# Transformer block: convolution and pooling branches, gated feed-forward, per-layer embedding gate

A Trainium2 kernel in raw Bass, and a series of changes to it. Each change is traced through the code, then its result is given.

The sync engine streams weights into two raw slots; ScalarE copies each unit to a high part, VectorE subtracts to get the low part, and TensorE forms three products per 128-row chunk into one of four PSUM banks. Semaphores such as `lo_ready`, `units_done` and `tiles_taken` pass units and tiles between the engines, and `At` expresses their counts as a constant plus a multiple of the loop register. VectorE scales the finished tiles and, in the gaps, runs a 31-tap convolution over the eight chunks of `a_conv` with two alternating partial sums, `conv_acc` and `sq[:, 1]`. Many of its own dependent operations go through the tally `op`, which counts increments of one semaphore and waits for them in `settle`. Inside hardware loops `enter` and `leave` tie that count to the iteration, and `leave` asserts that one iteration adds exactly `per`.

## The inputs

The reference program's inputs, by name, type and shape:

~~~text
x: float32 [1, 512, 2048]
p: float32 [1, 1, 512, 256]
mix_pre_g: float32 [2048]
w_in: float32 [2048, 7168]
conv_a_w: float32 [31, 1024]
conv_a_b: float32 [1024]
ln_a_g: float32 [1024]
ln_a_b: float32 [1024]
w_a_out: float32 [1024, 2048]
pool_w: float32 [4, 256, 256]
pool_scale: float32 [1024]
w_b_out: float32 [1024, 2048]
w_o: float32 [2048, 2048]
mix_post_g: float32 [2048]
ffn_pre_g: float32 [2048]
w_up: float32 [2048, 11264]
conv_f_w: float32 [3, 11264]
conv_f_b: float32 [11264]
w_down: float32 [5632, 2048]
ffn_post_g: float32 [2048]
w_ple: float32 [256, 2048]
w_ple_gate: float32 [2048, 2048]
ple_post_g: float32 [2048]
~~~

## The kernel

This version passes the check below. Parts that the changes do not touch are left out, as marked.

~~~python
from contextlib import ExitStack
import numpy as np
import concourse.bass as bass
from concourse import mybir
F32 = mybir.dt.float32
F32R = mybir.dt.float32r
ALU = mybir.AluOpType
ACT = mybir.ActivationFunctionType
P = 128
TOK = 512
BLK = TOK // P
D = 2048
DC = D // P
H = D // 2
HC = H // P
FF = 5632
FC = FF // P
CONV_W = 31
PAD = CONV_W - 1
WINDOWS = (2, 4, 8, 16)
PGD = H // len(WINDOWS)
PPAD = 16
FTAPS = 3
PLE = 256
PLEC = PLE // P
EPS = 1e-6
GRP = 4
NGRP = FC // GRP
UNIT = 8 * P
RAW, SLOTS, BANKS = 2, 4, 4
U_A = 0
U_B = U_A + 4 * HC
U_P = U_B + 2 * HC
U_M1 = U_P + 2
U_M2 = U_M1 + 3 * DC
U_O = U_M2 + 3 * DC
U_F = U_O + 2 * DC
U_L = U_F + 4 * FC + 8 * NGRP
U_G = U_L + 4
U_END = U_G + 2 * DC
T_A = DC
T_B = T_A + 2 * HC
T_P = T_B + HC
T_M1 = T_P + HC
T_M2 = T_M1 + 2 * DC
T_O = T_M2 + 2 * DC
T_F = T_O + DC
T_G = T_F + 2 * FC + DC * NGRP
Q_LN, Q_O, Q_X2, Q_F, Q_E = 0, HC, HC + DC, HC + 2 * DC, HC + 3 * DC
S_LN, S_X2, S_F, S_E = 0, HC, HC + DC, HC + 2 * DC
G_A, G_M1, G_M2, G_G = 0, HC, HC + DC, HC + 2 * DC
C_MIXPRE, C_MIXPOST, C_FFNPRE, C_FFNPOST, C_PLEPOST = 0, DC, 2 * DC, 3 * DC, 4 * DC
C_CAB = 5 * DC
C_LNG = C_CAB + HC
C_LNB = C_LNG + HC
C_PSC = C_LNB + HC
C_CAW = C_PSC + HC
C_CFB = C_CAW + CONV_W * HC
C_CFW = C_CFB + 2 * FC
C_ALL = C_CFW + FTAPS * 2 * FC
class At:
    def __init__(self, c, i=None, k=0):
        self.c, self.i, self.k = c, i, k
    def __add__(self, n):
        return At(self.c + n, self.i, self.k)
    def value(self):
        return self.c if self.i is None or self.k == 0 else self.i * self.k + self.c
    def slot(self, n):
        assert self.k % n == 0
        return self.c % n
    def raw_count(self):
        assert self.k % RAW == 0
        return At(16 * (self.c // RAW + 1), self.i, 16 * self.k // RAW)
class Tally:
    def __init__(self, eng, sem):
        self.eng, self.sem, self.at = eng, sem, At(0)
    def __call__(self, ins):
        ins.then_inc(self.sem, 1)
        self.at = self.at + 1
    def settle(self, but=0):
        self.eng.wait_ge(self.sem, (self.at + -but).value())
    def enter(self, i, per):
        self.base, self.at = self.at.c, At(self.at.c, i, per)
    def leave(self, n, per):
        assert self.at.c - self.base == per, f"the loop adds {self.at.c - self.base}, not {per}"
        self.at = At(self.base + n * per)
def build(nc, x, p, mix_pre_g, w_in, conv_a_w, conv_a_b, ln_a_g, ln_a_b, w_a_out, pool_w, pool_scale, w_b_out,
          w_o, mix_post_g, ffn_pre_g, w_up, conv_f_w, conv_f_b, w_down, ffn_post_g, w_ple, w_ple_gate,
          ple_post_g, out):
    xt_dram = nc.dram_tensor("xt_dram", (P, DC, TOK), F32, kind="Internal").ap()
    x2_dram = nc.dram_tensor("x2_dram", (P, DC, TOK), F32, kind="Internal").ap()
    ctx = ExitStack()
    with ctx:
        sem = lambda name: ctx.enter_context(nc.semaphore(name))
        cursor = [16512]
        def region(nbytes):
            at = cursor[0]
            cursor[0] += (nbytes + 63) // 64 * 64
            return at
        def place(name, shape, dt, offset):
            return nc.alloc_sbuf_tensor_at(name, shape, dt, offset=offset)
        FULL = DC * TOK * 4
        r_raw, r_whi, r_wlo = region(RAW * UNIT * 4), region(SLOTS * UNIT * 4), region(SLOTS * UNIT * 4)
        r1, r2, r3, r4 = region(FULL), region(FULL), region(FULL), region(FULL)
        r5 = region(HC * (PAD + TOK) * 4)
        w_raw = place("w_raw", [P, RAW, UNIT], F32, r_raw)
        w_hi = place("w_hi", [P, SLOTS, UNIT], F32R, r_whi)
        w_lo = place("w_lo", [P, SLOTS, UNIT], F32R, r_wlo)
        xg_hi = place("xg_hi", [P, DC, TOK], F32R, r1)
        xg_lo = place("xg_lo", [P, DC, TOK], F32R, r2)
        x2_back = place("x2_back", [P, DC, TOK], F32, r1)
        x3_hi = place("x3_hi", [P, DC, TOK], F32R, r2)
        y_nat = place("y_nat", [P, 2, BLK, TOK], F32, r2)
        xt = place("xt", [P, DC, TOK], F32, r3)
        pooled_hi = place("pooled_hi", [P, HC, TOK], F32R, r3)
        pooled_lo = place("pooled_lo", [P, HC, TOK], F32R, r3 + FULL // 2)
        merged = place("merged", [P, DC, TOK], F32, r3)
        x2 = place("x2", [P, DC, TOK], F32, r3)
        f_acc = place("f_acc", [P, DC, TOK], F32, r3)
        x3_lo = place("x3_lo", [P, DC, TOK], F32R, r3)
        x_nat = place("x_nat", [P, BLK, D], F32, r4)
        mixed_hi = place("mixed_hi", [P, HC, TOK], F32R, r4)
        mixed_lo = place("mixed_lo", [P, HC, TOK], F32R, r4 + FULL // 2)
        a_hi = place("a_hi", [P, HC, TOK], F32R, r4)
        a_lo = place("a_lo", [P, HC, TOK], F32R, r4 + FULL // 2)
        og = place("og", [P, DC, TOK], F32, r4)
# ... lines 127 to 133 left out
        pool_f = place("pool_f", [P, TOK], F32, r_pool + 12 * (PPAD + TOK))
        a_conv = place("a_conv", [P, HC, PAD + TOK], F32, r5)
        up_gate = place("up_gate", [P, 2 + TOK], F32, r5)
        up_val = place("up_val", [P, 2 + TOK], F32, r5 + 2112)
# ... lines 138 to 144 left out
        small = lambda name, shape: place(name, shape, F32, region(4 * int(np.prod(shape[1:]))))
        par = small("par", [P, C_ALL])
        ident = small("ident", [P, P])
        ones = small("ones", [P, P])
        diag = small("diag", [P, BLK, P])
        r_bc = small("r_bc", [P, TOK])
        sq = small("sq", [P, 2, TOK])
        acc = small("acc", [P, TOK])
        scaled = small("scaled", [P, TOK])
        sig = small("sig", [P, TOK])
        tmp = small("tmp", [P, TOK])
        conv_acc = small("conv_acc", [P, TOK])
        x_sums = small("x_sums", [P, 2 * BLK])
        x_sum = small("x_sum", [P, BLK])
# ... lines 159 to 163 left out
        ps = ctx.enter_context(nc.psum_tensor("ps", [P, 8, TOK], F32))
# ... lines 165 to 192 left out
        F_UP = lambda j: U_F if j == 0 else U_F + 4 * GRP + 24 * (j - 1)
        F_DOWN = lambda j: U_F + 4 * GRP + 24 * j + (4 * GRP if j < NGRP - 1 else 0)
        FT_UP = lambda j: T_F if j == 0 else T_F + 2 * GRP + 24 * (j - 1)
        FT_DOWN = lambda j: T_F + 2 * GRP + 24 * j + (2 * GRP if j < NGRP - 1 else 0)
        @block.sync
        def _(sp):
# ... lines 199 to 201 left out
            def load(u, src, width=P):
                if not (u.i is None and u.c < RAW):
                    sp.wait_ge(lo_ready, (u + (1 - RAW)).value())
                    sp.sem_inc(slots_freed, 1)
                s = u.slot(RAW)
                sp.dma_start(w_raw[:, s].rearrange("p (k n) -> p k n", n=width), src).then_inc(raw_in[s], 16)
            def column(u, w, col, halves=2):
                for h in range(halves):
                    load(u + h, w[:, 8 * h:8 * h + 8, bass.ds(col, P)])
# ... lines 211 to 229 left out
            def down(u, row, v):
                load(u, wdn[:, row:row + GRP, bass.ds(v, 2 * P)] if isinstance(row, int) else wdn[:, bass.ds(row, GRP), v:v + 2 * P], 2 * P)
# ... lines 232 to 279 left out
        def _(pe):
            pe.wait_ge(consts_ready, 2)
            def bank_free(t):
                if not (t.i is None and t.c < BANKS):
                    pe.wait_ge(tiles_taken, (t + (1 - BANKS)).value())
            def products(o, s, cols, hi, lo, start, stop):
                pe.matmul(o, w_hi[:, s, cols], hi, start=start, stop=False)
                pe.matmul(o, w_hi[:, s, cols], lo, start=False, stop=False)
                return pe.matmul(o, w_lo[:, s, cols], hi, start=False, stop=stop)
            def tile(u, t, hi, lo, chunks=DC, arrives=None):
                bank_free(t)
                for k in range(chunks):
                    if k % 8 == 0:
                        pe.wait_ge(lo_ready, (u + (k // 8 + 1)).value())
                    if arrives is not None:
                        pe.wait_ge(arrives, k + 1)
                    last = products(ps[:, t.slot(BANKS)], (u + k // 8).slot(SLOTS), slice(k % 8 * P, (k % 8 + 1) * P),
                                    hi[:, k], lo[:, k], k == 0, k == chunks - 1)
                    if k % 8 == 7:
                        last.then_inc(units_done, 1)
            def spread(n):
                pe.wait_ge(diag_ready, n)
                for b in range(BLK):
                    mm = pe.matmul(ps[:, B_BC, b * P:(b + 1) * P], ones[:], diag[:, b], start=True, stop=True)
                mm.then_inc(spread_done, 1)
            def token_sums(added, count):
                pe.wait_ge(added, count)
                for b in range(BLK):
                    mm = pe.matmul(ps[:, B_SUM, b:b + 1], acc[:, b * P:(b + 1) * P], ones[:, 0:1], start=True, stop=True)
                mm.then_inc(sums_done, 1)
# ... lines 310 to 334 left out
            for n in range(2):
                u = At(U_P + n)
                pe.wait_ge(lo_ready, (u + 1).value())
                for j in range(4):
                    g, mo = 2 * n + j // 2, j % 2
# ... lines 340 to 346 left out
            def branch(first_u, first_t, n, hi, lo, ready, count):
                with pe.Fori(0, n // 4) as i:
                    for j in range(4):
                        tile(At(first_u + 3 * j, i, 12), At(first_t + 2 * j, i, 8), xg_hi, xg_lo)
                        if j == 0:
                            pe.wait_ge(ready, count)
                        tile(At(first_u + 3 * j + 2, i, 12), At(first_t + 2 * j + 1, i, 8), hi, lo, chunks=HC)
# ... lines 354 to 364 left out
            spread(3)
            def up(u, t, c, arrives=None):
                for j in range(2):
                    tile(u + (4 * c + 2 * j), t + (2 * c + j), xg_hi, xg_lo, arrives=arrives if j == 0 else None)
                    if arrives is not None and j == 0:
                        token_sums(squares_added, S_X2 + DC)
                        spread(4)
            def down(u, t, half):
                for v in range(DC // 2):
                    pe.wait_ge(lo_ready, (u + (v + 1)).value())
                    for j in range(2):
                        bank_free(t + (2 * v + j))
                        for k in range(GRP):
                            at = k * 2 * P + j * P
                            last = products(ps[:, (t + (2 * v + j)).slot(BANKS)], (u + v).slot(SLOTS), slice(at, at + P),
                                            g_hi[:, half, k], g_lo[:, half, k], k == 0, k == GRP - 1)
                    last.then_inc(units_done, 1)
            for c in range(GRP):
                up(At(F_UP(0)), At(FT_UP(0)), c, arrives=x2g_ready if c == 0 else None)
            with pe.Fori(0, (NGRP - 1) // 2) as i:
                for s in range(2):
                    for c in range(GRP):
                        up(At(F_UP(1 + s), i, 48), At(FT_UP(1 + s), i, 48), c)
                    pe.wait_ge(g_ready, At(GRP * (1 + s), i, 2 * GRP).value())
                    down(At(F_DOWN(s), i, 48), At(FT_DOWN(s), i, 48), s)
            pe.wait_ge(g_ready, FC)
# ... lines 391 to 427 left out
        def _(act):
            f = act.activation
            def split(u):
                act.wait_ge(raw_in[u.slot(RAW)], u.raw_count().value())
                f(w_hi[:, u.slot(SLOTS)], w_raw[:, u.slot(RAW)], ACT.Copy).then_inc(hi_ready, 1)
            def step(u, ahead=True):
                act.wait_ge(units_done, (u + 1).value())
                if ahead:
                    split(u + SLOTS)
            def standard_deviation(n, total, src):
                f(std[:], src, ACT.Sqrt, bias=eps[:], scale=1.0 / total).then_inc(std_ready, 1)
# ... lines 439 to 444 left out
            for j in range(2):
                act.dma_start(par_nat[0:n, 1 + j], taps[j * n:(j + 1) * n]).then_inc(par_in1, 16)
            act.dma_start(par_nat[0:2 * FC, 3], conv_f_b.rearrange("(c p) -> c p", p=P)).then_inc(par_in1, 16)
            for k in range(FTAPS):
                act.dma_start(par_nat[0:2 * FC, 4 + k], conv_f_w[k].rearrange("(c p) -> c p", p=P)).then_inc(par_in1, 16)
            act.wait_ge(par_ready, 1)
            for h in range(2):
                act.wait_ge(x_in[h], 16 * BLK)
                for b in range(BLK):
# ... lines 454 to 457 left out
                    for c in (2 * (h * BLK + b), 2 * (h * BLK + b) + 1):
                        act.wait_ge(x_turned, c + 1)
                        f(xg_hi[:, c], ps[:, c % BANKS], ACT.Identity, scale=par[:, C_MIXPRE + c:C_MIXPRE + c + 1]).then_inc(xg_hi_ready, 1)
                    if h == 1:
                        split(At(b))
# ... lines 463 to 465 left out
            def sigmoid(t):
                act.wait_ge(tiles_taken, (t + 1).value())
                f(sig[:], scaled[:], ACT.Sigmoid).then_inc(sigmoid_ready, 1)
            with act.Fori(0, HC // 2) as i:
# ... lines 470 to 481 left out
            for n in range(2):
                step(At(U_P + n))
                for j in range(4):
                    c = 4 * n + j
                    f(mixed_hi[:, c], ps[:, (T_P + c) % BANKS], ACT.Identity, scale=par[:, C_PSC + c:C_PSC + c + 1]).then_inc(mixed_hi_ready, 1)
            with act.Fori(0, 3 * DC // 16) as i:
                for j in range(4):
# ... lines 489 to 493 left out
            for j in range(4):
                u = At(U_M1 + 9 * DC // 4 + 3 * j)
                step(u)
                for c in (2 * j, 2 * j + 1):
                    act.wait_ge(centred, c + 1)
                    if c >= 2:
                        act.wait_ge(squares_added, c - 1)
                    f(sq[:, c % 2], a_conv[:, c, PAD:], ACT.Square).then_inc(squares_ready, 1)
                step(u + 1)
                sigmoid(At(T_M1 + 3 * DC // 2 + 2 * j))
# ... lines 504 to 506 left out
            for c in range(HC):
                act.wait_ge(ln_scaled, c + 1)
                if c > 0:
                    act.wait_ge(a_ready, c)
                f(tmp[:], scaled[:] if c % 2 == 0 else conv_acc[:], ACT.Silu, bias=par[:, C_LNB + c:C_LNB + c + 1]).then_inc(silu_ready, 1)
                act.wait_ge(silu_ready, c + 1)
                f(a_hi[:, c], tmp[:], ACT.Copy).then_inc(a_hi_ready, 1)
# ... lines 514 to 523 left out
            with act.Fori(0, DC // 4) as i:
                for j in range(4):
                    u = At(U_O + 2 * j, i, 8)
                    step(u)
                    step(u + 1)
                    act.wait_ge(tiles_taken, At(T_O + j - 1, i, 4).value())
                    f(og[:, bass.ds(i * 4 + j, 1)], ps[:, j:j + 1], ACT.Identity, scale=par[:, bass.ds(i * 4 + (C_MIXPOST + j), 1)])
                    f(sq[:, j % 2], ps[:, j], ACT.Square).then_inc(squares_ready, 1)
            act.wait_ge(sums_done, 2)
            standard_deviation(3, D, ps[:, B_SUM, 0:BLK])
            for c in range(DC):
                act.wait_ge(x2_ready, c + 1)
                f(xg_hi[:, c], x2[:, c], ACT.Identity, scale=par[:, C_FFNPRE + c:C_FFNPRE + c + 1]).then_inc(x2g_hi_ready, 1)
                if c >= 2:
                    act.wait_ge(squares_added, S_X2 + c - 1)
                f(sq[:, c % 2], x2[:, c], ACT.Square).then_inc(squares_ready, 1)
            def param(base, q):
                return par[:, q.c + base:q.c + base + 1] if q.i is None else par[:, bass.ds(q.i * q.k + (q.c + base), 1)]
            def up(u, t, q, half, first=False):
                def high(c):
                    act.wait_ge(ff_ready, (q + (c + 1)).value())
                    f(g_hi[:, half, c], ff_prod[:], ACT.Copy).then_inc(g_hi_ready, 1)
                def first_tap(dst, src, c, j):
                    act.wait_ge(tiles_taken, (t + (2 * c + j + 1)).value())
                    f(dst[:], src[:, 0:TOK], ACT.Identity, scale=param(C_CFW + j * FC, q + c),
                      bias=param(C_CFB + j * FC, q + c)).then_inc(first_tap_ready, 1)
                for c in range(GRP):
# ... lines 551 to 558 left out
                    step(u + (4 * c + 2))
                    act.wait_ge(gate_conv_ready, (q + (c + 1)).value())
                    f(gelu_g[:], gate_c[:], ACT.Gelu_apprx_tanh).then_inc(gelu_ready, 1)
                    step(u + (4 * c + 3))
# ... lines 563 to 573 left out
            for v in range(DC // 2):
                step(At(F_DOWN(NGRP - 1) + v))
                for j in range(2):
                    m = 2 * v + j
                    act.wait_ge(tiles_taken, FT_DOWN(NGRP - 1) + m + 1)
                    if m >= 2:
                        act.wait_ge(squares_added, S_F + m - 1)
                    f(sq[:, m % 2], f_acc[:, m], ACT.Square).then_inc(squares_ready, 1)
            for n in range(4):
                step(At(U_L + n))
# ... lines 584 to 591 left out
            def gate(u, t, m, j, ahead=True):
                step(u, ahead)
                step(u + 1, ahead)
                f(sig[:], ps[:, j], ACT.Sigmoid).then_inc(sigmoid_ready, 1)
                act.wait_ge(tiles_taken, (t + 1).value())
                act.wait_ge(squares_added, (m + (S_E + j - 1)).value())
                src = e_buf[:, bass.ds(m.i * m.k + (m.c + j), 1)] if m.i is not None else e_buf[:, m.c + j:m.c + j + 1]
                f(sq[:, j % 2], src, ACT.Square).then_inc(squares_ready, 1)
            with act.Fori(0, DC // 4 - 1) as i:
                for j in range(4):
# ... lines 602 to 613 left out
        def _(dve):
# ... lines 615 to 617 left out
            def split(u):
                dve.wait_ge(hi_ready, (u + 1).value())
                s = u.slot(SLOTS)
                dve.tensor_tensor(w_lo[:, s], w_raw[:, u.slot(RAW)], as_f32(w_hi[:, s]), ALU.subtract).then_inc(lo_ready, 1)
            def step(u):
                split(u + SLOTS)
            def scale_tile(dst, t):
                dve.tensor_tensor(dst, ps[:, t.slot(BANKS)], r_bc[:], ALU.mult).then_inc(tiles_taken, 1)
            def factor(n, dst=r_bc):
                dve.wait_ge(std_ready, n)
                op(dve.reciprocal(rstd[:], std[:]))
                op.settle()
                for b in range(BLK):
                    ins = dve.tensor_scalar(diag[:, b], ident[:], rstd[:, b:b + 1], None, ALU.mult)
                ins.then_inc(diag_ready, 1)
                dve.wait_ge(spread_done, n if n == 1 else n + 1)
                op(dve.tensor_copy(dst[:], ps[:, B_BC]))
                op.settle()
            def clear_acc():
                op(dve.memset(acc[:], 0.0))
                op.settle()
            def low(dst, src, hi, done):
                dve.tensor_tensor(dst, src, as_f32(hi), ALU.subtract).then_inc(done, 1)
            def scaled_low(dst, src, scale, hi, done):
                dve.scalar_tensor_tensor(out=dst, in0=src, scalar=scale, in1=as_f32(hi), op0=ALU.mult, op1=ALU.subtract).then_inc(done, 1)
            def normed(dst, src, g):
                op(dve.scalar_tensor_tensor(out=dst, in0=src, scalar=g, in1=r_bc[:], op0=ALU.mult, op1=ALU.mult))
            def add_squares(slot, made, added):
                dve.wait_ge(squares_ready, made)
                if not isinstance(added, int) or added > 0:
                    dve.wait_ge(squares_added, added)
                dve.tensor_tensor(acc[:], acc[:], sq[:, slot], ALU.add).then_inc(squares_added, 1)
            dve.wait_ge(par_turned, 1)
            dve.tensor_copy(par[:, 0:C_CAW], ps[:, B_PAR, 0:C_CAW]).then_inc(par_ready, 1)
            dve.wait_ge(par_ready, 1)
            for c in range(DC):
                dve.wait_ge(xg_hi_ready, c + 1)
                scaled_low(xg_lo[:, c], ps[:, c % BANKS], par[:, C_MIXPRE + c:C_MIXPRE + c + 1], xg_hi[:, c], xg_ready)
                dve.tensor_copy(xt[:, c], ps[:, c % BANKS]).then_inc(tiles_taken, 1)
                if c >= HC and c % 2 == 1:
                    split(At((c - HC) // 2))
            dve.wait_ge(x_squares, 2 * BLK)
            dve.tensor_tensor(x_sum[:], x_sums[:, 0:BLK], x_sums[:, BLK:2 * BLK], ALU.add).then_inc(x_sums_ready, 1)
            dve.wait_ge(par_turned, 2)
            op(dve.tensor_copy(par[:, C_CAW:C_CFB], ps[:, B_PAR, C_CAW:C_CFB]))
            op(dve.tensor_copy(par[:, C_CFB:C_ALL], ps[:, B_PAR2, 0:C_ALL - C_CFB]))
            dve.wait_ge(consts_ready, 3 + PPAD)
            factor(1)
            op(dve.memset(a_conv[:, :, 0:PAD], 0.0))
            clear_acc()
            def conv_taps(c, first, last):
                chunk = lambda k: flat(a_conv[:, bass.ds(c, 1), k:k + TOK])
                sums = (conv_acc[:], sq[:, 1])
                for k in range(first, last):
                    weight = par[:, bass.ds(c + (C_CAW + k * HC), 1)]
                    op.settle(but=1 if k > 0 else 0)
                    if k == 0:
                        op(dve.tensor_scalar(sums[0], chunk(0), weight, par[:, bass.ds(c + C_CAB, 1)], ALU.mult, ALU.add))
                    elif k == 1:
                        op(dve.tensor_scalar(sums[1], chunk(1), weight, None, ALU.mult))
                    else:
                        op(dve.scalar_tensor_tensor(out=sums[k % 2], in0=chunk(k), scalar=weight, in1=sums[k % 2],
                                                    op0=ALU.mult, op1=ALU.add))
                if last == CONV_W:
                    op.settle()
                    op(dve.tensor_tensor(chunk(PAD), sums[0], sums[1], ALU.add))
                    op.settle()
                    op(dve.tensor_tensor(acc[:], acc[:], chunk(PAD), ALU.add))
            per = 2 + CONV_W + 2
            with dve.Fori(0, HC // 2) as i:
                op.enter(i, per)
                for j in range(2):
                    u, t = At(U_A + 4 * j, i, 8), At(T_A + 2 * j, i, 4)
                    taps = ((7, 13), (13, 19), (19, 26), (26, CONV_W)) if j == 1 else ((0, 0), (0, 0), (0, 0), (0, 7))
                    step(u)
                    conv_taps(i, *taps[0])
                    step(u + 1)
                    scale_tile(scaled[:], t)
                    conv_taps(i, *taps[1])
                    step(u + 2)
                    conv_taps(i, *taps[2])
                    step(u + 3)
                    scale_tile(tmp[:], t + 1)
                    dve.wait_ge(tiles_taken, (t + 2).value())
                    dve.wait_ge(sigmoid_ready, At(G_A + j + 1, i, 2).value())
                    op(dve.tensor_tensor(flat(a_conv[:, bass.ds(i * 2 + j, 1), PAD:]), tmp[:], sig[:], ALU.mult))
                    conv_taps(i, *taps[3])
            op.leave(HC // 2, per)
            def gated(dst, t, sigmoids, done):
                dve.wait_ge(sigmoid_ready, sigmoids.value())
                dve.tensor_tensor(dst, ps[:, t.slot(BANKS)], sig[:], ALU.mult).then_inc(done, 1)
            op(dve.memset(u_pool[:, 0:PPAD], 0.0))
            dve.wait_ge(xt_out, 16)
            def pooled_low(c):
                dve.wait_ge(pooled_hi_ready, c + 1)
                low(pooled_lo[:, c], pool_f[:], pooled_hi[:, c], pooled_ready)
            B_TAPS = (0, 6, 12, 17, 22, 25, 28, 30, CONV_W)
            for c in range(HC):
                w = WINDOWS[c // 2]
                step(At(U_B + 2 * c))
                if c > 0:
                    pooled_low(c - 1)
                conv_taps(HC // 2, B_TAPS[c], B_TAPS[c + 1])
                step(At(U_B + 2 * c + 1))
                scale_tile(u_pool[:, PPAD:], At(T_B + c))
                dve.wait_ge(tiles_taken, T_B + c + 1)
                have, s = 1, u_pool
                while have < w:
                    dst = s_pool[:, have.bit_length() % 2]
                    op.settle()
                    op(dve.tensor_tensor(dst[:, 2 * have - 1:], s[:, 2 * have - 1:], s[:, have - 1:PPAD + TOK - have], ALU.add))
                    s, have = dst, 2 * have
                op.settle()
                op(dve.tensor_tensor(pool_f[:, 0:w - 1], s[:, PPAD:PPAD + w - 1], inv_count[:, 0:w - 1], ALU.mult))
                op.settle()
                op(dve.tensor_tensor(pool_f[:, 0:w - 1], pool_f[:, 0:w - 1], u_pool[:, PPAD:PPAD + w - 1], ALU.subtract))
                dve.scalar_tensor_tensor(out=pool_f[:, w - 1:], in0=s[:, PPAD + w - 1:], scalar=1.0 / w,
                                         in1=u_pool[:, PPAD + w - 1:], op0=ALU.mult, op1=ALU.subtract).then_inc(pool_f_ready, 1)
                dve.wait_ge(pool_f_ready, c + 1)
            pooled_low(HC - 1)
            for n in range(2):
                step(At(U_P + n))
                for j in range(4):
                    c = 4 * n + j
                    dve.wait_ge(mixed_hi_ready, c + 1)
                    scaled_low(mixed_lo[:, c], ps[:, (T_P + c) % BANKS], par[:, C_PSC + c:C_PSC + c + 1], mixed_hi[:, c], tiles_taken)
            per = CONV_W + 2
            with dve.Fori(0, 3 * DC // 16) as i:
                op.enter(i, per)
                for j in range(4):
                    c = i + (HC // 2 + 1)
                    taps = ((8 * j, 8 * j + 3), (8 * j + 3, 8 * j + 5), (8 * j + 5, min(8 * j + 8, CONV_W)))
                    u, t = At(U_M1 + 3 * j, i, 12), At(T_M1 + 2 * j, i, 8)
                    step(u)
                    conv_taps(c, *taps[0])
                    step(u + 1)
                    scale_tile(scaled[:], t)
                    conv_taps(c, *taps[1])
                    step(u + 2)
                    gated(flat(merged[:, bass.ds(i * 4 + j, 1)]), t + 1, At(G_M1 + j + 1, i, 4), tiles_taken)
                    conv_taps(c, *taps[2])
            op.leave(3 * DC // 16, per)
            op.settle()
            dve.tensor_scalar(acc[:], acc[:], 1.0 / H, None, ALU.mult).then_inc(mean_sum_ready, 1)
            dve.wait_ge(spread_done, 2)
            op(dve.tensor_copy(tmp[:], ps[:, B_BC]))
            clear_acc()
            for j in range(4):
                u, t = At(U_M1 + 9 * DC // 4 + 3 * j), At(T_M1 + 3 * DC // 2 + 2 * j)
                step(u)
                for c in (2 * j, 2 * j + 1):
                    dve.tensor_tensor(a_conv[:, c, PAD:], a_conv[:, c, PAD:], tmp[:], ALU.subtract).then_inc(centred, 1)
                step(u + 1)
                scale_tile(scaled[:], t)
                for c in (2 * j, 2 * j + 1):
                    add_squares(c % 2, Q_LN + c + 1, S_LN + c)
                step(u + 2)
                gated(merged[:, 3 * DC // 4 + j], t + 1, At(G_M1 + 3 * DC // 4 + j + 1), tiles_taken)
            factor(2, dst=acc)
            n_buf = (scaled, conv_acc)
            for c in range(HC):
                if c >= 2:
                    dve.wait_ge(silu_ready, c - 1)
                dve.scalar_tensor_tensor(out=n_buf[c % 2][:], in0=a_conv[:, c, PAD:], scalar=par[:, C_LNG + c:C_LNG + c + 1],
                                         in1=acc[:], op0=ALU.mult, op1=ALU.mult).then_inc(ln_scaled, 1)
                if c > 0:
                    dve.wait_ge(a_hi_ready, c)
                    low(a_lo[:, c - 1], tmp[:], a_hi[:, c - 1], a_ready)
            dve.wait_ge(a_hi_ready, HC)
            low(a_lo[:, HC - 1], tmp[:], a_hi[:, HC - 1], a_ready)
            with dve.Fori(0, DC // 4) as i:
                for j in range(4):
# ... lines 790 to 794 left out
                    gated(tmp[:], t + 1, At(G_M2 + j + 1, i, 4), tiles_taken)
                    dve.wait_ge(tiles_taken, (t + 2).value())
                    m = flat(merged[:, bass.ds(i * 4 + j, 1)])
                    dve.tensor_tensor(m, m, tmp[:], ALU.add).then_inc(merged_ready, 1)
            clear_acc()
            for c in range(DC):
                dve.wait_ge(merged_hi_ready, c + 1)
                low(xg_lo[:, c], merged[:, c], xg_hi[:, c], merged_split)
            with dve.Fori(0, DC // 4) as i:
                for j in range(4):
                    u, t = At(U_O + 2 * j, i, 8), At(T_O + j, i, 4)
                    step(u)
                    step(u + 1)
                    dve.wait_ge(squares_ready, At(Q_O + j + 1, i, 4).value())
                    dve.wait_ge(tiles_taken, t.value())
                    dve.tensor_tensor(acc[:], acc[:], sq[:, j % 2], ALU.add).then_inc(tiles_taken, 1)
            factor(3)
            clear_acc()
            dve.wait_ge(xt_in, 16)
            t_buf = (scaled, conv_acc)
            def x2_tail(c):
                dve.wait_ge(x2g_hi_ready, c + 1)
                scaled_low(xg_lo[:, c], x2[:, c], par[:, C_FFNPRE + c:C_FFNPRE + c + 1], xg_hi[:, c], x2g_ready)
                add_squares(c % 2, Q_X2 + c + 1, S_X2 + c)
            for c in range(DC):
                op(dve.tensor_tensor(t_buf[c % 2][:], og[:, c], r_bc[:], ALU.mult))
                op.settle()
                dve.tensor_tensor(x2[:, c], xt[:, c], t_buf[c % 2][:], ALU.add).then_inc(x2_ready, 1)
                if c > 0:
                    x2_tail(c - 1)
# ... lines 825 to 827 left out
            def param(base, q):
                return par[:, q.c + base:q.c + base + 1] if q.i is None else par[:, bass.ds(q.i * q.k + (q.c + base), 1)]
            def up(u, t, q, half, first=False):
                def last_taps(dst, src, c, j, tally):
                    dve.wait_ge(first_tap_ready, At(2 * (q.c + c) + j + 1, q.i, 2 * q.k).value())
                    dve.wait_ge(tiles_taken, (t + (2 * c + j + 1)).value())
                    op(dve.scalar_tensor_tensor(out=dst[:], in0=src[:, 1:1 + TOK], scalar=param(C_CFW + 2 * FC + j * FC, q + c),
                                                in1=dst[:], op0=ALU.mult, op1=ALU.add))
                    op.settle()
                    tally(dve.scalar_tensor_tensor(out=dst[:], in0=src[:, 2:2 + TOK], scalar=param(C_CFW + 4 * FC + j * FC, q + c),
                                                   in1=dst[:], op0=ALU.mult, op1=ALU.add))
                def product(c):
                    last_taps(val_c, up_val, c, 1, op)
                    op.settle()
                    dve.wait_ge(gelu_ready, (q + (c + 1)).value())
                    dve.tensor_tensor(ff_prod[:], gelu_g[:], val_c[:], ALU.mult).then_inc(ff_ready, 1)
                def product_low(c):
                    dve.wait_ge(g_hi_ready, (q + (c + 1)).value())
                    low(g_lo[:, half, c], ff_prod[:], g_hi[:, half, c], g_ready)
                for c in range(GRP):
# ... lines 848 to 862 left out
            def down(u, t, last=False):
                for v in range(DC // 2):
                    step(u + v)
                    for j in range(2):
                        m = 2 * v + j
                        dve.tensor_tensor(f_acc[:, m], f_acc[:, m], ps[:, (t + m).slot(BANKS)], ALU.add).then_inc(tiles_taken, 1)
                        if last and m > 0:
                            add_squares((m - 1) % 2, Q_F + m, S_F + m - 1)
                if last:
                    add_squares((DC - 1) % 2, Q_F + DC, S_F + DC - 1)
# ... lines 873 to 886 left out
            def x3_low(c):
                dve.wait_ge(x3_hi_ready, c + 1)
                low(x3_lo[:, c], x2_back[:, c], x3_hi[:, c], x3_split)
            for n in range(4):
# ... lines 891 to 895 left out
                for c in range(4 * n, 4 * n + 4):
                    normed(t_buf[c % 2][:], f_acc[:, c], par[:, C_FFNPOST + c:C_FFNPOST + c + 1])
                    op.settle()
                    dve.tensor_tensor(x2_back[:, c], x2_back[:, c], t_buf[c % 2][:], ALU.add).then_inc(x3_ready, 1)
                    if c > 0:
                        x3_low(c - 1)
            x3_low(DC - 1)
            def gate(u, t, m, j, ahead=True):
                if ahead:
                    step(u)
                    step(u + 1)
                n = m + j
                e = flat(e_buf[:, bass.ds(m.i * m.k + n.c, 1)]) if m.i is not None else e_buf[:, n.c]
                dve.wait_ge(sigmoid_ready, (n + (G_G + 1)).value())
                dve.tensor_tensor(e, e, sig[:], ALU.mult).then_inc(tiles_taken, 1)
                add_squares(j % 2, (n + (Q_E + 1)).value(), (n + S_E).value())
            with dve.Fori(0, DC // 4 - 1) as i:
# ... lines 913 to 917 left out
            for c in range(DC):
                normed(t_buf[c % 2][:], e_buf[:, c], par[:, C_PLEPOST + c:C_PLEPOST + c + 1])
                op.settle()
                dve.tensor_tensor(x2_back[:, c], x2_back[:, c], t_buf[c % 2][:], ALU.add).then_inc(y_ready, 1)
NAMES = ["x", "p", "mix_pre_g", "w_in", "conv_a_w", "conv_a_b", "ln_a_g", "ln_a_b", "w_a_out", "pool_w", "pool_scale",
         "w_b_out", "w_o", "mix_post_g", "ffn_pre_g", "w_up", "conv_f_w", "conv_f_b", "w_down", "ffn_post_g", "w_ple",
         "w_ple_gate", "ple_post_g"]
def kernel(**inputs):
# ... lines 926 to 929 left out
    for name in NAMES:
        a = np.ascontiguousarray(inputs[name])
        arrays[f"in_{name}"] = a
        args.append(nc.dram_tensor(f"in_{name}", a.shape, mybir.dt.from_np(a.dtype), kind="ExternalInput").ap())
    out = nc.dram_tensor("out_0", (1, TOK, D), F32, kind="ExternalOutput").ap()
# ... lines 935 to 938 left out
~~~

## The check

Each version is built for the chip and then run in the instruction-level simulator with its race detector on. The run must end, and the outputs must be finite and agree with the reference within bounds. A version can fail by a data race (a PSUM bank conflict among them), a semaphore race, a deadlock, NaN or inf, wrong values, a read of memory that it has not written, or a refusal by the build. The simulator fills memory that was never written with NaN and refuses most reads of bytes that still belong to an earlier tile.

## Change 1, to the kernel above

~~~diff
--- before.py
+++ after.py
@@ -717,7 +717,7 @@
                 step(At(U_B + 2 * c))
                 if c > 0:
                     pooled_low(c - 1)
-                conv_taps(HC // 2, B_TAPS[c], B_TAPS[c + 1])
+                conv_taps(HC // 2, 4 * c, min(4 * c + 4, CONV_W))
                 step(At(U_B + 2 * c + 1))
                 scale_tile(u_pool[:, PPAD:], At(T_B + c))
                 dve.wait_ge(tiles_taken, T_B + c + 1)
~~~

The change replaces the `B_TAPS` boundaries that spread the convolution taps of chunk `HC // 2` over the eight pooling steps with uniform groups of four, the last ending at `CONV_W`. Two things are to be checked: whether the groups run every tap once and in order, with the closing sum issued once, and whether `settle(but=1)` still covers the last write of `sums[k % 2]` when pooling operations separate two groups.

`c` runs from 0 to 7, and `4 * c, min(4 * c + 4, CONV_W)` gives (0, 4), (4, 8) and so on to (24, 28), then (28, 31). Seven groups of four and one of three make 31 taps, each group starting where the one before it ended. `last == CONV_W` holds only at `c == 7`, so the closing sum into `chunk(PAD)` and the addition to `acc` are issued once.

Between tap 4c - 1 and tap 4c the pooling step issues counted operations: for a window of 2, one pass of `while have < w` and two writes of `pool_f[:, 0:w - 1]`. The Trainium skill (PSUM — Partial Sum Buffer) states that VectorE's queue is strict FIFO, so `op.settle(but=1)` leaves only the newest counted operation open. At tap 4c that is the subtraction into `pool_f`, which no tap touches. At tap 4c + 1 it is tap 4c, which writes the other entry of `sums`. Tap 0 waits for every counted operation, and so for all writes of `a_conv`.

Verdict: it passes the check.

Result: the version passed the check.

## Change 2, to the kernel above

~~~diff
--- before.py
+++ after.py
@@ -688,7 +688,7 @@
                 op.enter(i, per)
                 for j in range(2):
                     u, t = At(U_A + 4 * j, i, 8), At(T_A + 2 * j, i, 4)
-                    taps = ((7, 13), (13, 19), (19, 26), (26, CONV_W)) if j == 1 else ((0, 0), (0, 0), (0, 0), (0, 7))
+                    taps = ((5, 11), (11, 17), (17, 24), (24, CONV_W)) if j == 1 else ((0, 0), (0, 0), (0, 0), (0, 5))
                     step(u)
                     conv_taps(i, *taps[0])
                     step(u + 1)
~~~

The change moves the tap boundaries in the `HC // 2` loop, so that `j == 0` runs five taps instead of seven and each later group starts and, except the last, ends two taps earlier. Two things are to be checked: whether `settle(but=1)` at the new group starts covers the last write of `sums[k % 2]`, and whether the groups cover each tap once so that `op` counts `per` increments.

`split` increments `lo_ready` and `scale_tile` increments `tiles_taken`; neither passes through `op`. Before taps 5, 11 and 17 the newest counted operations are therefore taps 4, 10 and 16. VectorE's queue is strict FIFO by the Trainium skill (PSUM — Partial Sum Buffer), so `settle(but=1)` waits through taps 3, 9 and 15, the last writers of `sums[1]`. Before tap 24 the newest counted operation is the `j == 1` write of `a_conv`, so the wait reaches tap 23, beyond tap 22, the last writer of `sums[0]`. The write left open goes to row 2i + 1, while tap 24 reads row i, and these are never equal.

At `j == 0` three groups are empty and (0, 5) runs five taps. At `j == 1` the groups run 6, 6, 7 and 7, each from the end of the one before: 31 taps in all. Only (24, 31) meets `last == CONV_W`, adding two closing operations. With two writes of `a_conv` the iteration counts 35, which is `per = 2 + CONV_W + 2`.

Verdict: it passes the check.

Result: the version passed the check.

## Change 3, on top of change 2

~~~diff
--- before.py
+++ after.py
@@ -77,8 +77,8 @@
     def __call__(self, ins):
         ins.then_inc(self.sem, 1)
         self.at = self.at + 1
-    def settle(self, but=0):
-        self.eng.wait_ge(self.sem, (self.at + -but).value())
+    def settle(self):
+        self.eng.wait_ge(self.sem, self.at.value())
     def enter(self, i, per):
         self.base, self.at = self.at.c, At(self.at.c, i, per)
     def leave(self, n, per):
@@ -667,23 +667,18 @@
             clear_acc()
             def conv_taps(c, first, last):
                 chunk = lambda k: flat(a_conv[:, bass.ds(c, 1), k:k + TOK])
-                sums = (conv_acc[:], sq[:, 1])
                 for k in range(first, last):
                     weight = par[:, bass.ds(c + (C_CAW + k * HC), 1)]
-                    op.settle(but=1 if k > 0 else 0)
+                    op.settle()
                     if k == 0:
-                        op(dve.tensor_scalar(sums[0], chunk(0), weight, par[:, bass.ds(c + C_CAB, 1)], ALU.mult, ALU.add))
-                    elif k == 1:
-                        op(dve.tensor_scalar(sums[1], chunk(1), weight, None, ALU.mult))
+                        op(dve.tensor_scalar(conv_acc[:], chunk(0), weight, par[:, bass.ds(c + C_CAB, 1)], ALU.mult, ALU.add))
                     else:
-                        op(dve.scalar_tensor_tensor(out=sums[k % 2], in0=chunk(k), scalar=weight, in1=sums[k % 2],
-                                                    op0=ALU.mult, op1=ALU.add))
+                        dst = chunk(PAD) if k == CONV_W - 1 else conv_acc[:]
+                        op(dve.scalar_tensor_tensor(out=dst, in0=chunk(k), scalar=weight, in1=conv_acc[:], op0=ALU.mult, op1=ALU.add))
                 if last == CONV_W:
                     op.settle()
-                    op(dve.tensor_tensor(chunk(PAD), sums[0], sums[1], ALU.add))
-                    op.settle()
                     op(dve.tensor_tensor(acc[:], acc[:], chunk(PAD), ALU.add))
-            per = 2 + CONV_W + 2
+            per = 2 + CONV_W + 1
             with dve.Fori(0, HC // 2) as i:
                 op.enter(i, per)
                 for j in range(2):
@@ -711,13 +706,12 @@
             def pooled_low(c):
                 dve.wait_ge(pooled_hi_ready, c + 1)
                 low(pooled_lo[:, c], pool_f[:], pooled_hi[:, c], pooled_ready)
-            B_TAPS = (0, 6, 12, 17, 22, 25, 28, 30, CONV_W)
             for c in range(HC):
                 w = WINDOWS[c // 2]
                 step(At(U_B + 2 * c))
                 if c > 0:
                     pooled_low(c - 1)
-                conv_taps(HC // 2, B_TAPS[c], B_TAPS[c + 1])
+                conv_taps(HC // 2, 4 * c, min(4 * c + 4, CONV_W))
                 step(At(U_B + 2 * c + 1))
                 scale_tile(u_pool[:, PPAD:], At(T_B + c))
                 dve.wait_ge(tiles_taken, T_B + c + 1)
@@ -741,7 +735,7 @@
                     c = 4 * n + j
                     dve.wait_ge(mixed_hi_ready, c + 1)
                     scaled_low(mixed_lo[:, c], ps[:, (T_P + c) % BANKS], par[:, C_PSC + c:C_PSC + c + 1], mixed_hi[:, c], tiles_taken)
-            per = CONV_W + 2
+            per = CONV_W + 1
             with dve.Fori(0, 3 * DC // 16) as i:
                 op.enter(i, per)
                 for j in range(4):
~~~

The change accumulates all taps in `conv_acc`, settles fully before each tap, lets the last tap write `chunk(PAD)`, lowers both `per` values by one, and replaces `B_TAPS` with groups of four. Two things are to be checked: whether each `per` equals the increments `op` makes in one iteration of its loop, and whether the last tap may write `chunk(PAD)` while reading `chunk(k)` from the same bytes.

One iteration of the first loop passes `op` two writes of `a_conv`, 31 taps (5 at `j == 0`, then 6, 6, 7 and 7) and one addition to `acc`. That is 34, and `per = 2 + CONV_W + 1` is 34. In the second loop `taps` runs 8 taps for `j` of 0, 1 and 2 and 7 for `j == 3`, then one addition: 32, equal to `per = CONV_W + 1`. In the pooling loop the groups (0, 4) to (28, 31) also cover 31 taps.

`CONV_W - 1` is 30 and so is `PAD`, so at tap 30 `chunk(k)` and `chunk(PAD)` are the same elements, 30 to 541 of the row. Each output element is computed from the input element at its own position and from `conv_acc`, so no write lands on an element that another output still needs. Earlier taps read part of that range too, and the full `op.settle()` before tap 30 waits for all of them. The `op.settle()` after it orders the write before the addition to `acc` reads it.

Verdict: it passes the check.

Result: the version passed the check.

## Change 4, to the kernel above

~~~diff
--- before.py
+++ after.py
@@ -670,7 +670,7 @@
                 sums = (conv_acc[:], sq[:, 1])
                 for k in range(first, last):
                     weight = par[:, bass.ds(c + (C_CAW + k * HC), 1)]
-                    op.settle(but=1 if k > 0 else 0)
+                    op.settle(but=1)
                     if k == 0:
                         op(dve.tensor_scalar(sums[0], chunk(0), weight, par[:, bass.ds(c + C_CAB, 1)], ALU.mult, ALU.add))
                     elif k == 1:
~~~

The change makes `conv_taps` call `op.settle(but=1)` before every tap, including `k == 0`, which previously waited for all counted operations. Two things are to be checked: whether the last reader of `conv_acc` from the previous chunk has finished before tap 0 overwrites it, and whether the writes to `a_conv` that tap 0 reads through `chunk(0)` are complete in every iteration, the first included.

The last reader of `conv_acc` in a chunk is `op(dve.tensor_tensor(chunk(PAD), sums[0], sums[1], ALU.add))`, and the counted addition to `acc` follows it. At the next chunk's tap 0 the newest counted operation is that addition or a later one, so `op.settle(but=1)` waits through the closing sum. The overwrite of `conv_acc` is ordered.

In the first loop, `j == 0` issues the counted product of `tmp` and `sig` into row 2i of `a_conv`, then calls `conv_taps(i, *taps[3])` with (0, 7). Let the count at loop entry be B. The product raises it to B + 1, and tap 0 waits for B, which `clear_acc()` already awaited. At i = 0 the product writes row 0, elements 30 to 541, and tap 0 reads row 0, elements 0 to 511: 482 shared elements with no wait between. For i of 1 to 3 rows 2i and i differ.

The Trainium skill (VectorE: DVE Perf Modes) states that adjacent VectorE operations do not make a read after a write safe. Tap 0 races with the product.

Verdict: it fails with a data race.

Result: the version failed with a data race.

~~~text
RaceCondition: Single-core race (core 0)
READ(a_conv_77) without proper synchronization with prior op WRITE(a_conv_77) which is DVE instruction #55, but this READ is only synchronized with DVE instructions through #54.
Prior Instruction I-7199 : DVE TensorTensor out=[dt.float32@a_conv_77_set:R[DVE_tmp_7206][[4336, 128], [1, 512]]] in=[dt.float32@tmp_96_set:[[512, 128], [1, 512]], dt.float32@sig_95_set:[[512, 128], [1, 512]]] op=AluOpType.mult  update:S[dve_chain]++1
[cut]
~~~
